# A change to a kernel

A Trainium2 kernel in Tile for eight cores. Each change is traced through the code before it is run; then its result is given, and at the end why.

## The inputs

From the reference program:

~~~python
D_MODEL = 2048
BATCH = 1
SEQ = 256
DEPTH = 2
W_CONV = D_MODEL // 2
HEAD_DIM = 64
N_Q_HEADS = (D_MODEL // 2) // HEAD_DIM
N_KV_HEADS = N_Q_HEADS // 4
GQA_GROUP = N_Q_HEADS // N_KV_HEADS
W_ATT = N_Q_HEADS * HEAD_DIM
W_KV = N_KV_HEADS * HEAD_DIM
W_MIX = W_CONV + W_ATT
IN_SPLITS = [W_CONV, W_CONV, W_CONV, W_ATT, W_KV, W_KV, W_ATT]
W_IN = sum(IN_SPLITS)
CONV_WIDTH = 31
CONV_PAD = CONV_WIDTH // 2
WINDOW = 128
BLK = 128
NUM_BUCKETS = 32
MAX_DISTANCE = 128
PLE_DIM = 256
EPS = 1e-6
NEG = -1e30
kernel_name = "hybrid_conv_swa_parallel_encoder"
_drawn_inputs = setup_float32
def setup_float32(seed: int = 0) -> dict:
    key = jax.random.key(0)
    ks = jax.random.split(key, 16)
    f32 = jnp.float32
    nrm = lambda k, shp, s: (jax.random.normal(k, shp, f32) * s)
    return {
        "x": nrm(ks[0], (BATCH, SEQ, D_MODEL), 1.0),
        "p": nrm(ks[1], (DEPTH, BATCH, SEQ, PLE_DIM), 1.0),
        "norm_g": 1.0 + nrm(ks[2], (DEPTH, D_MODEL), 0.02),
        "w_in": nrm(ks[3], (DEPTH, D_MODEL, W_IN), D_MODEL ** -0.5),
        "conv_w": nrm(ks[4], (DEPTH, CONV_WIDTH, W_CONV), CONV_WIDTH ** -0.5),
        "conv_b": nrm(ks[5], (DEPTH, W_CONV), 0.02),
        "cln_g": 1.0 + nrm(ks[6], (DEPTH, W_CONV), 0.02),
        "cln_b": nrm(ks[7], (DEPTH, W_CONV), 0.02),
        "sink": nrm(ks[8], (DEPTH, N_Q_HEADS), 0.5),
        "rel_bias": nrm(ks[9], (NUM_BUCKETS, N_Q_HEADS), 0.5),
        "w_out": nrm(ks[10], (DEPTH, W_MIX, D_MODEL), W_MIX ** -0.5),
        "w_pe": nrm(ks[11], (DEPTH, PLE_DIM, D_MODEL), PLE_DIM ** -0.5),
        "pe_g": 1.0 + nrm(ks[12], (DEPTH, D_MODEL), 0.02),
        "w_pg": nrm(ks[13], (DEPTH, D_MODEL, D_MODEL), D_MODEL ** -0.5),
        "final_g": 1.0 + nrm(ks[14], (D_MODEL,), 0.02),
    }
def setup_float32(seed=0):
    import zlib
    import numpy as np
    out = dict(_drawn_inputs(seed))
    spreads = {}
    factors = {'norm_g': 6.237,
     'conv_b': 4.911,
     'cln_g': 8.0,
     'cln_b': 8.0,
     'sink': 8.0,
     'pe_g': 23.48,
     'final_g': 7.728}
    for name, (base, spread) in spreads.items():
        noise = np.random.default_rng([zlib.crc32(name.encode()), seed]).standard_normal(out[name].shape)
        drawn = base * np.exp(spread * noise) if base else spread * noise
        out[name] = __import__('jax').numpy.asarray(drawn.astype(out[name].dtype))
    for name, factor in factors.items():
        out[name] = (out[name] * factor).astype(out[name].dtype)
    return out
def setup_inputs():
    return {k: jnp.asarray(v).astype(jnp.bfloat16) for k, v in setup_float32(0).items()}
~~~

## The kernel

This version passes the check below. Parts that the changes do not touch are left out, as marked.

~~~python
import numpy as np
import concourse.bass as bass
from concourse import mybir
from concourse.replica_groups import get_hbm_peer
BF = mybir.dt.bfloat16
F32 = mybir.dt.float32
FH = mybir.dt.float16
ALU = mybir.AluOpType
ACT = mybir.ActivationFunctionType
AX = mybir.AxisListType
ENG = mybir.EngineType
EPS = 1e-6
TAPS = (24, 22)
NEG = -1e30
SEG_OFF = {"val": 0, "glu": 1024, "z": 2048, "q": 3072, "k": 4096, "v": 4352, "bz": 4608}
SLOT = {"glu": 0, "val": 256, "q": 512, "bz": 768, "z": 1024, "k": 1280, "v": 1344}
def input_shard_spec():
    return {}
def _bucket_table():
    rel = np.arange(512) - 255
    half, max_exact = 16, 8
    ret = (rel > 0).astype(np.int32) * half
# ... lines 23 to 32 left out
def kernel(tc, ins, outs):
    with tc.manual_schedule(engines={ENG.PE, ENG.DVE, ENG.Activation, ENG.SP, ENG.Pool}):
        _kernel(tc, ins, outs)
def _kernel(tc, ins, outs):
    nc = tc.nc
    sp = nc.sync
    V, A, P, T = nc.vector, nc.scalar, nc.gpsimd, nc.tensor
    out = outs[0]
    x, p = ins["x"], ins["p"]
    with tc.sbuf_pool(name="sb", bufs=1) as sb, tc.psum_pool(name="ps", bufs=8) as pp, \
            tc.tile_pool(name="dr", bufs=1, space=bass.MemoryType.DRAM) as dr:
        def ps(shape=(128, 512), dtype=F32):
            return pp.tile(list(shape), dtype, name="ps", tag="ps")
        def new(nm, shape, dt=F32, tag=None):
            return sb.tile(list(shape), dt, name=nm, tag=tag or nm)
        pt = new("pt", [128, 4, 256], BF)
        rng = new("rng", [16, 128], BF)
        A.dma_start(out=rng[:], in_=ins["norm_g"][0].rearrange("(k c) -> k c", c=128))
# ... lines 51 to 58 left out
        A.dma_start(out=xh[:, 1, :], in_=x[0, 128:256, bass.ds(aeven * 1024, 1024)])
        L2 = range(2)
# ... lines 61 to 78 left out
        A.activation(out=warm[:], in_=wz[:, 0:1], func=ACT.Tanh)
# ... lines 80 to 84 left out
        V.tensor_copy(out=idb[:], in_=idf[:])
# ... lines 86 to 90 left out
        def load(out_, in_, depth=None):
            d = sp.dma_start(out=out_, in_=in_)
            if depth and len(chain) >= depth:
                tc.add_manual_dep(d.ins, chain[-depth].ins.name,
                                  mybir.DependencyInfo(mybir.DependencyClass.Sync, mybir.DependencyReason.DATA),
                                  reason="bound the loads queued ahead of an exchange")
            chain.append(d)
        win = [new(f"win{l}", [128, 8, 1408], BF, tag=f"win{l}") for l in L2]
        def load_win(l, seg, parts=1, depth=None, only=None):
            w = 64 if seg in "kv" else 256
            src = ins["w_in"][l].rearrange("(k p) c -> p k c", p=128)
            cs = bass.ds(pair * w + SEG_OFF[seg], w)
            n = 8 // parts
            for i in range(parts) if only is None else [only]:
                if l == 0:
                    s_ = src[:, bass.ds(par * 8 + i * n, n), cs]
                else:
                    s_ = ins["w_in"][l].rearrange("(r j p) c -> p r j c", p=128, j=2)[:, i * n:(i + 1) * n, bass.ds(par, 1), cs]
                    s_ = s_.rearrange("p r j c -> p (r j) c")
                load(win[l][:, i * n:(i + 1) * n, SLOT[seg]:SLOT[seg] + w], s_, depth)
# ... lines 111 to 138 left out
        idh = new("idh", [128, 128], FH)
        V.tensor_copy(out=idh[:], in_=idf[:])
        idb2 = new("idb2", [128, 128], BF)
        V.tensor_scalar(out=idb2[:], in0=idf[:], scalar1=0.5, scalar2=None, op0=ALU.mult)
# ... lines 143 to 152 left out
        V.tensor_copy(out=selK[:, 64:128], in_=idb[:, 0:64])
        V.tensor_copy(out=selV[:], in_=idb[:, 64:128])
        with tc.collective(replica_groups=[list(range(8))], shared_outs=shared, sems=39) as cc:
            sems = list(cc.sems)
            def gather(dst, src, repeat="R p f -> S p R f", rearrange=None):
                s = sems.pop(0)
                inc = cc.remote_dma_broadcast_einops(dst[:], src, remote_sem=s, repeat=repeat if not rearrange else None,
                                                     rearrange=rearrange)
                cc.wait_inc(s, inc, acquire=[dst[:]])
            def swap(dst, src):
                s = sems.pop(0)
                for arm in tc.SwitchCoreId([ENG.Pool], n=128):
                    peer = get_hbm_peer(arm.pa)
                    cc.remote_dma(dst[:], src[:], remote_sem=s, pid=peer.peer_pid, routing_id=peer.peer_routing_id,
                                  dma_engine_mask=peer.peer_dma_mask)
                cc.wait_inc(s, 16, acquire=[dst[:]])
            def rsqrt_cols(nm, ssum, n, scale):
                tmp = new(nm + "_t", [128, n])
                V.tensor_scalar(out=tmp[:], in0=ssum, scalar1=scale, scalar2=EPS, op0=ALU.mult, op1=ALU.add)
                dst = new(nm, [128, n])
                P.tensor_tensor(out=dst[:], in0=tmp[:], in1=mhalf[:, 0:n], op=ALU.pow)
                return dst
            def rowcast(bc, src, ident):
                for i in range(src.shape[1]):
                    T.matmul(bc[:, 128 * i:128 * i + 128], lhsT=src[:, i:i + 1].broadcast_to([128, 128]), rhs=ident[:],
                             start=True, stop=True)
            def split2(nm, src, between=None):
                hi, lo = new(nm + "_hi", [128, 2], BF), new(nm + "_lo", [128, 2], BF)
                V.tensor_copy(out=hi[:], in_=src)
                if between:
                    between()
                V.tensor_tensor(out=lo[:], in0=src, in1=hi[:], op=ALU.subtract)
                return hi, lo
            def rowcast2(bc, terms):
                for i in L2:
                    for term in terms:
                        T.matmul(bc[:, 128 * i:128 * i + 128], lhsT=term[:, i:i + 1].broadcast_to([128, 128]), rhs=idb2[:],
                                 start=term is terms[0], stop=term is terms[1])
            def fill(dst, n):
                for _ in range(n):
                    T.matmul(dst[:], lhsT=wz[:, 0:128], rhs=wz[:, 0:dst.shape[1]], start=True, stop=True)
            rp = ps((128, 128), BF)
            T.transpose(rp[:, 0:16], rng[:], idb[0:16, 0:16])
# ... lines 196 to 199 left out
            def x_stat(t):
                junk = new(f"junk{t}", [128, 1024], BF, tag="junk")
                return A.activation(out=junk[:], in_=xh[:, t, :], func=ACT.Square, accum_out=xss[:, t:t + 1])
            x_stat(0)
            for k in range(8):
# ... lines 205 to 207 left out
                if k % 2:
                    A.activation(out=hT[:, k, :], in_=tp[:], func=ACT.Copy, scale=cng[:, k:k + 1])
                else:
                    V.tensor_scalar(out=hT[:, k, :], in0=tp[:], scalar1=cng[:, k:k + 1], scalar2=None, op0=ALU.mult)
            ccw = new("ccw", [128, 62], BF)
            cols = new("cols", [128, 16])
            ccwf = new("ccwf", [128, 62])
            diag = []
            def load_ccw():
                tp = ps((128, 64), BF)
                T.transpose(tp[:, 0:62], rcw[:], idb[0:62, 0:62])
                V.tensor_copy(out=ccw[:], in_=tp[:, 0:62])
                V.tensor_copy(out=ccwf[:], in_=tp[:, 0:62])
            def build_diag(l):
                d = new(f"diag{l}", [128, 31, 128], BF, tag="diag")
                diag.append(d)
                if l == 1:
                    act_taps(1, 0, 15)
                    return
                for a, b in ((0, 8), (8, 16), (16, 24)):
                    diag_taps(0, a, b)
            def act_taps(l, a, b):
                for k in range(a, b):
                    A.activation(out=diag[l][:, k, :], in_=idb[:], func=ACT.Copy, scale=ccwf[:, 31 * l + k:31 * l + k + 1])
            def diag_taps(l, a, b):
                V.tensor_tensor(out=diag[l][:, a:b, :], in0=idb[:].unsqueeze(1).broadcast_to([128, b - a, 128]),
                                in1=ccw[:, 31 * l + a:31 * l + b].unsqueeze(2).broadcast_to([128, b - a, 128]), op=ALU.mult)
            load_ccw()
            build_diag(0)
            gate_x = x_stat(1)
            def load_cols():
                tp = ps((128, 128), BF)
                T.transpose(tp[:], rows[:], idb[:])
                V.tensor_copy(out=cols[:], in_=tp[:, 0:16])
# ... lines 242 to 246 left out
            def side_bias():
                for hh in L2:
                    tp = ps()
                    T.matmul(tp[:], lhsT=rb[:, hh:hh + 1].broadcast_to([33, 128]), rhs=bt[:], start=True, stop=True)
                    ts = new(f"ts{hh}", [128, 512], BF)
                    A.copy(out=ts[:], in_=tp[:])
                    td = dr.tile([128, 512], BF, name=f"td{hh}")
                    tds.append((td, ts))
            def side_store(g):
                gated(lambda: [load(td[:], ts[:]) for td, ts in tds], g)
            def side_read():
                for hh in L2:
                    tt = new(f"toep{hh}", [128, 384], BF)
                    d = tds[hh][0][:]
                    sp.dma_start(out=tt[:], in_=bass.AP(tensor=d.tensor, offset=d.offset + 127, ap=[[511, 128], [1, 384]]))
                    toep.append(tt)
            def load_e():
                load(pt[:], p.rearrange("l b (t p) c -> p (l b t) c", p=128))
                load(wpe[:], ins["w_pe"].rearrange("l (k p) c -> p (l k) c", p=128)[:, :, bass.ds(pid * 256, 256)])
            def load_wo(l_, ks):
                load_sq(wout[l_], ins["w_out"][l_], ks)
            def load_wg(l_, ks):
                load_sq(wpg[l_], ins["w_pg"][l_], ks)
            def load_xo():
                load(xo[:], x[0].rearrange("(t p) c -> p t c", p=128)[:, :, bass.ds(pid * 256, 256)])
            def load_tail():
                sp.dma_start(out=pegr[:], in_=ins["pe_g"][1:2, cs256].broadcast_to([128, 256]))
                sp.dma_start(out=fgr[:], in_=ins["final_g"][cs256].unsqueeze(0).broadcast_to([128, 256]))
            wout = [new("wo0", [128, 16, 256], BF)]
            wpg = [new("wg0", [128, 16, 256], BF)]
            def load_sq(dst, src, order, depth=3):
                for k in order:
                    load(dst[:, k:k + 4, :],
                         src.rearrange("(k p) c -> p k c", p=128)[:, k:k + 4, bass.ds(pid * 256, 256)], depth)
            def gated(fn, inst):
                n = len(chain)
                fn()
                tc.add_manual_dep(chain[n].ins, inst.ins.name,
                                  mybir.DependencyInfo(mybir.DependencyClass.Sync, mybir.DependencyReason.DATA),
                                  reason="keep the DMA queues free for exchanges")
            eT = new("eT", [128, 4, 256], F32)
            pT = new("pT", [128, 4, 256], BF, tag="junk")
# ... lines 289 to 291 left out
            def load_h():
                tp = ps((128, 512), BF)
                for j in L2:
                    for t in L2:
                        T.transpose(tp[:, 256 * j + 128 * t:256 * j + 128 * t + 128], xo[:, t, 128 * j:128 * j + 128], idb[:])
                A.copy(out=h[:].rearrange("p j c -> p (j c)"), in_=tp[:])
            def e_tr(tp, a, b):
                for i in range(a, b):
                    for t in L2:
                        T.transpose(tp[:, 256 * i + 128 * t:256 * i + 128 * t + 128],
                                    pt[:, 2 * (i // 2) + t, 128 * (i % 2):128 * (i % 2) + 128], idb[:])
            est = new("est", [128, 4])
            def e_mm():
                ep = [ps(), ps()]
                for j in L2:
                    for k in L2:
                        T.matmul(ep[0][:, 256 * j:256 * j + 256], lhsT=wpe[:, k, 128 * j:128 * j + 128],
                                 rhs=pT[:, k, :], start=k == 0, stop=k == 1)
                for t in L2:
                    for k in L2:
                        T.matmul(ep[1][:, 256 * t:256 * t + 256], lhsT=pT[:, 2 + k, 128 * t:128 * t + 128],
                                 rhs=wpe[:, 2 + k, :], start=k == 0, stop=k == 1)
                return ep
            def e_out(ep):
                v3 = [e_[:].rearrange("p (j c) -> p j c", j=2) for e_ in ep]
                A.activation(out=esq[:, 0:2, :], in_=v3[0], func=ACT.Square)
                for t in L2:
                    A.activation(out=esq[:, 2 + t, :], in_=ep[1][:, 256 * t:256 * t + 256], func=ACT.Square,
                                 accum_out=est[:, 2 + t:3 + t])
            def e_copy(ep):
                for i, e_ in enumerate(ep):
                    V.tensor_copy(out=eT[:, 2 * i:2 * i + 2, :], in_=e_[:].rearrange("p (j c) -> p j c", j=2))
            def e_stat(estp):
                for t in L2:
                    for j in L2:
                        T.matmul(estp[:, t:t + 1], lhsT=esq[:, j, 128 * t:128 * t + 128],
                                 rhs=onesb[:], start=j == 0, stop=j == 1)
            def e_send(estp):
                g = V.tensor_copy(out=est[:, 0:2], in_=estp)
                gather(est_all, est[:])
                gated(lambda: load_wg(0, (12,)), g)
            def e_rstd(c):
                ess, est_ = new(f"ess{c}", [128, 2]), new(f"est_{c}", [128, 2])
                o = slice(2 * c, 2 * c + 2)
                V.tensor_reduce(out=ess[:], in_=est_all[:, :, o].rearrange("p r f -> p f r"), axis=AX.X, op=ALU.add)
                V.tensor_scalar(out=est_[:], in0=ess[:], scalar1=1.0 / 2048, scalar2=EPS, op0=ALU.mult, op1=ALU.add)
                P.tensor_tensor(out=re[:, o], in0=est_[:], in1=mhalf[:, 0:2], op=ALU.pow)
            pegh = new("pegh", [128, 256])
            def e_scale0(ebc):
                for j in L2:
                    V.scalar_tensor_tensor(out=eh[:, j, :], in0=eT[:, j, :], scalar=cols[:, 6 + j:7 + j],
                                           in1=ebc[:], op0=ALU.mult, op1=ALU.mult)
            def e_scale1():
                V.tensor_scalar(out=pegh[:], in0=pegr[:], scalar1=0.5, scalar2=None, op0=ALU.mult)
                for t in L2:
                    V.scalar_tensor_tensor(out=eh[:, 2 + t, :], in0=eT[:, 2 + t, :], scalar=re[:, 2 + t:3 + t],
                                           in1=pegh[:], op0=ALU.mult, op1=ALU.mult)
            rx = None
            for l in L2:
                def rhs(k, t):
                    if l == 0:
                        return hT[:, k, :]
                    return he[t][:, k, :]
                TS = [None] if l == 0 else [0, 1]
                def part(acc, base, o, t):
                    dst = acc[:, base:base + 256] if t is None else acc[:, base + 128 * t:base + 128 * t + 128]
                    for k in range(8):
                        T.matmul(dst, lhsT=win[l][:, k, o:o + 128], rhs=rhs(k, t), start=k == 0, stop=k == 7)
                def pair_part(acc, s):
                    for t in TS:
                        for c in L2:
                            part(acc, 256 * c, SLOT[s] + 128 * c, t)
                def own(acc):
                    return acc[:, bass.ds(vpar * 256, 256)]
                def theirs(acc):
                    return acc[:, bass.ds(apar, 256)]
                def tile_(nm, dt=F32, w=256, tag=None):
                    return new(nm + str(l), [128, w], dt, tag=tag or nm)
                def msum(nm, acc, recv):
                    s_ = tile_(nm + "m")
                    V.tensor_tensor(out=s_[:], in0=acc, in1=recv, op=ALU.add)
                    return s_
                def mscale(nm, s_, dt=F32, scale=None):
                    o = tile_(nm, dt)
                    if scale is None:
                        V.tensor_tensor(out=o[:], in0=s_[:], in1=rh[:], op=ALU.mult)
                    else:
                        V.scalar_tensor_tensor(out=o[:], in0=s_[:], scalar=scale, in1=rh[:], op0=ALU.mult, op1=ALU.mult)
                    return o
                gl, vl = ps(), ps()
                st1 = [new(f"st1{l}{i}", [128, 256], FH, tag=f"st1{i}") for i in L2]
                st2 = new(f"st2{l}", [128, 2, 256], F32, tag="st2")
                rh = tile_("rh")
                def half_rstd():
                    rbc = ps((128, 256))
                    rowcast2(rbc, split2(f"rx{l}", rx[:, 0:2]))
                    A.copy(out=rh[:], in_=rbc[:])
                if l == 0:
                    side_bias()
                    gated(lambda: load_win(0, "q", 2, None, 0), gate_x)
                    swap(xsr, xss)
                    for k in range(8):
                        for c in L2:
                            T.matmul(gl[:, 256 * c:256 * c + 256], lhsT=win[0][:, k, SLOT["glu"] + 128 * c:SLOT["glu"] + 128 * c + 128],
                                     rhs=hT[:, k, :], start=k + c == 0, stop=k + c == 8)
                    g = A.copy(out=st1[0][:], in_=theirs(gl))
                    swap(xr1[l][0], st1[0])
                    gated(lambda: load_win(0, "q", 2, None, 1), g)
                    act_taps(0, 27, 31)
                    pair_part(vl, "val")
                    xs2 = new("xs2", [128, 2])
                    V.tensor_tensor(out=xs2[:], in0=xss[:], in1=xsr[:], op=ALU.add)
                    rx = rsqrt_cols("rx", xs2[:], 2, 1.0 / 2048)
                    g = A.copy(out=st1[1][:], in_=theirs(vl))
                    swap(xr1[l][1], st1[1])
                    side_store(g)
                    load_win(0, "z", 2)
                    side_read()
                    kv, qq_ = ps((128, 256)), ps()
                    part(kv, 0, SLOT["k"], None)
                    half_rstd()
                    A.copy(out=st2[:, 0, :], in_=kv[:])
                    for k in range(8):
                        for c in L2:
                            T.matmul(qq_[:, 256 * c:256 * c + 256], lhsT=win[0][:, k, SLOT["q"] + 128 * c:SLOT["q"] + 128 * c + 128],
                                     rhs=hT[:, k, :], start=k + c == 0, stop=k + c == 8)
                else:
                    def by_k(acc, s_, t, ks):
                        for k in ks:
                            for c in L2:
                                o = SLOT[s_] + 128 * c
                                T.matmul(acc[:, 256 * c + 128 * t:256 * c + 128 * t + 128], lhsT=win[1][:, k, o:o + 128],
                                         rhs=he[t][:, k, :], start=k + c + t == 0, stop=k + c + t == 9)
# ... lines 425 to 430 left out
                    hss = new("hss", [128, 2])
                    V.tensor_reduce(out=hss[:], in_=hst[:].rearrange("p r f -> p f r"), axis=AX.X, op=ALU.add)
                    rx = rsqrt_cols("rx1", hss[:], 2, 1.0 / 2048)
                    diag_taps(1, 23, 31)
                    by_k(gl, "glu", 1, range(8))
                    g = A.copy(out=st1[0][:], in_=theirs(gl))
                    swap(xr1[l][0], st1[0])
                    gated(lambda: load_win(1, "q", 2, 3, 1), g)
                    by_k(vl, "val", 1, range(8))
                    g = A.copy(out=st1[1][:], in_=theirs(vl))
                    swap(xr1[l][1], st1[1])
                    w1 = new("w1", [128, 32, 256], BF, tag="win0")
                    wout.append(w1[:, 0:16, :])
                    wpg.append(w1[:, 16:32, :])
                    gated(lambda: (load_win(1, "z", 2, 3), load_wo(1, (0,))), g)
                    half_rstd()
                    for t in L2:
                        part(kv, 0, SLOT["k"], t)
                    A.copy(out=st2[:, 0, :], in_=kv[:])
                    for ks in (range(4), range(4, 8)):
                        for t in L2:
# ... lines 452 to 456 left out
                vhm = msum("vh", own(vl), xr1[l][1][:])
                gt = tile_("gt")
                A.activation(out=gt[:], in_=gh[:], func=ACT.Tanh)
                gate_w1 = A.copy(out=st2[:, 1, :], in_=theirs(qq_))
                swap(xr2[l], st2)
                vh = mscale("vh", vhm)
                V.scalar_tensor_tensor(out=apad[:, 15:271], in0=gt[:], scalar=1.0, in1=vh[:], op0=ALU.add, op1=ALU.mult)
                if l == 1:
                    gated(lambda: (load_win(1, "bz", 2, 3), load_wo(1, (4, 8))), gate_w1)
                else:
                    gated(lambda: (load_e(), load_win(0, "bz", 2, 3), load_wo(0, (0,))), gate_w1)
                    load_cols()
                    V.tensor_scalar(out=halfg[:], in0=cols[:, 2:6], scalar1=0.5, scalar2=None, op0=ALU.mult)
                    V.tensor_copy(out=sinkf[:], in_=sink[:])
                cb = cols[:, l:l + 1]
                cps = [ps((128, 128)), ps((128, 128))]
                zl = ps()
                def conv(t, a, b):
                    for k in range(a, b):
                        T.matmul(cps[t][:], lhsT=diag[l][:, k, :],
                                 rhs=apad[:, k + 128 * t:k + 128 * t + 128], start=k == 0, stop=k == 30 and t == 0)
                acc, acc16 = tile_("acc", F32, 128), tile_("acc16", FH, 128)
                def taps(a, b):
                    for k in range(a, b):
                        src, w = apad[:, k + 128:k + 256], ccwf[:, 31 * l + k:31 * l + k + 1]
                        if k == TAPS[l]:
                            V.tensor_scalar(out=acc[:], in0=src, scalar1=w, scalar2=None, op0=ALU.mult)
                        else:
                            V.scalar_tensor_tensor(out=(acc16 if k == 30 else acc)[:], in0=src, scalar=w, in1=acc[:],
                                                   op0=ALU.mult, op1=ALU.add)
                y16, ysq = tile_("y16", FH), tile_("ysq", BF)
                lp = ps((128, 16))
                def y_stats(t):
                    o = slice(128 * t, 128 * t + 128)
                    A.activation(out=y16[:, o], in_=cps[t][:], func=ACT.Identity, bias=cb)
                    A.activation(out=ysq[:, o], in_=cps[t][:], func=ACT.Square, bias=cb)
                def y_mm(t):
                    o = slice(128 * t, 128 * t + 128)
                    T.matmul(lp[:, t:t + 1], lhsT=y16[:, o], rhs=onesk[:], start=True, stop=True)
                    T.matmul(lp[:, 2 + t:3 + t], lhsT=ysq[:, o], rhs=onesk[:], start=True, stop=True)
                conv(0, 0, 31)
                y_stats(0)
                conv(1, 0, 12)
                taps(TAPS[l], 28)
                kvbm = msum("kvb", kv[:], xr2[l][:, 0, :])
                taps(28, 29)
                kvb = mscale("kvb", kvbm, FH, 2.0)
                taps(29, 30)
                qbm = msum("qb", own(qq_), xr2[l][:, 1, :])
                taps(30, 31)
                qb_ = mscale("qb", qbm, FH, 0.25)
                kp, vp = ps((128, 256)), ps((128, 128))
                T.matmul(kp[:], lhsT=selK[:], rhs=kvb[:], start=True, stop=True)
                for kb in L2:
                    T.matmul(vp[:, 64 * kb:64 * kb + 64], lhsT=kvb[:, 128 * kb:128 * kb + 128], rhs=selV[:],
                             start=True, stop=True)
                kz, vz = tile_("kz", FH), tile_("vz", FH, 128)
                A.copy(out=kz[:], in_=kp[:])
                A.copy(out=vz[:], in_=vp[:])
                y_mm(0)
                conv(1, 12, TAPS[l])
                T.matmul(cps[1][:], lhsT=idh[:], rhs=acc16[:], start=False, stop=True)
                y_stats(1)
                sc = [ps(), ps()]
                def scores(hh):
                    for qq in L2:
                        o = sc[hh][:, 256 * qq:256 * qq + 256]
                        T.matmul(o, lhsT=qb_[64 * hh:64 * hh + 64, 128 * qq:128 * qq + 128],
                                 rhs=(kz if hh else kvb)[64 * hh:64 * hh + 64, :], start=True, stop=True)
                e = new(f"e{l}", [128, 4, 256], FH, tag="e")
                den, nm, es = tile_("den", F32, 4), tile_("nm", F32, 4), tile_("es", F32, 4)
                mx, ns = tile_("mx", F32, 4), tile_("ns", F32, 4)
                sb_ = new(f"sb{l}", [128, 4, 256], F32, tag="scb")
                def rowmax(hh, between=None):
                    for qq in L2:
                        i = 2 * hh + qq
                        V.tensor_tensor_reduce(out=sb_[:, i, :], in0=sc[hh][:, 256 * qq:256 * qq + 256],
                                               in1=toep[hh][:, 128 * (1 - qq):128 * (1 - qq) + 256], scale=1.0,
                                               scalar=sinkf[:, 2 * l + hh:2 * l + hh + 1], op0=ALU.add, op1=ALU.max,
                                               accum_out=mx[:, i:i + 1])
                    if between:
                        between()
                    V.tensor_scalar(out=nm[:, 2 * hh:2 * hh + 2], in0=mx[:, 2 * hh:2 * hh + 2], scalar1=-1.0, scalar2=None,
                                    op0=ALU.mult)
                    V.tensor_scalar(out=ns[:, 2 * hh:2 * hh + 2], in0=mx[:, 2 * hh:2 * hh + 2], scalar1=-1.0,
                                    scalar2=sinkf[:, 2 * l + hh:2 * l + hh + 1], op0=ALU.mult, op1=ALU.add)
                def exps(hh):
                    for qq in L2:
                        i = 2 * hh + qq
                        A.activation(out=e[:, i, :], in_=sb_[:, i, :], func=ACT.Exp,
                                     bias=nm[:, i:i + 1], accum_out=den[:, i:i + 1])
                    if hh:
                        A.activation(out=es[:], in_=ns[:], func=ACT.Exp)
                def send_half(nm_, acc, dst):
                    st = tile_(nm_, FH)
                    g = A.copy(out=st[:], in_=theirs(acc))
                    swap(dst, st)
                    return g
                scores(0)
                if l == 0:
                    ptp = ps((128, 1024), BF)
                    e_tr(ptp, 0, 2)
                y_mm(1)
                lst = tile_("lst", F32, 4)
                gate_lst = V.tensor_copy(out=lst[:], in_=lp[:, 0:4])
                gather(lst_all[l], lst[:])
                rowmax(0)
                if l == 0:
                    gated(lambda: load_wo(0, (4, 8, 12)), gate_lst)
                    e_tr(ptp, 2, 4)
                    A.copy(out=pT[:].rearrange("p i c -> p (i c)"), in_=ptp[:])
                else:
                    gated(lambda: (load_wo(1, (12,)), load_wg(1, (0,))), gate_lst)
                scores(1)
                pair_part(zl, "z")
                exps(0)
                ls, rm = tile_("ls", F32, 4), tile_("rm", FH, 4)
                m2, var, var2 = tile_("m2", F32, 2), tile_("var", F32, 2), tile_("var2", F32, 2)
                V.tensor_reduce(out=ls[:], in_=lst_all[l][:].rearrange("p r f -> p f r"), axis=AX.X, op=ALU.add)
                V.tensor_tensor(out=m2[:], in0=ls[:, 0:2], in1=ls[:, 0:2], op=ALU.mult)
                V.tensor_tensor(out=var[:], in0=ls[:, 2:4], in1=m2[:], op=ALU.subtract)
                V.tensor_scalar(out=var2[:], in0=var[:], scalar1=0.0, scalar2=EPS, op0=ALU.max, op1=ALU.add)
                P.tensor_tensor(out=rm[:, 0:2], in0=var2[:], in1=mhalf[:, 0:2], op=ALU.pow)
                g3 = send_half("st3", zl, xr3[l])
                gated(lambda: load_wg(1, (4, 8)) if l else (load_xo(), load_wg(0, (0, 4))), g3)
                rowmax(1, lambda: V.tensor_tensor(out=rm[:, 2:4], in0=ls[:, 0:2], in1=rm[:, 0:2], op=ALU.mult))
                exps(1)
                bl, lbc = ps(), ps()
                bzp = [(c, t) for t in TS for c in L2]
                bzm = [(c, t, k) for c, t in bzp for k in range(8)]
                for i, (c, t, k) in enumerate(bzm):
                    if i == (8 if l else 4):
                        rowcast(lbc, rm, idh)
                    o, w = SLOT["bz"] + 128 * c, 256 if t is None else 128
                    T.matmul(bl[:, 256 * c + 128 * (t or 0):256 * c + 128 * (t or 0) + w], lhsT=win[l][:, k, o:o + 128],
                             rhs=rhs(k, t), start=k == 0, stop=k == 7)
                t1, t2, th, uh = tile_("t1", tag="ghm"), tile_("t2", FH, tag="vhm"), tile_("lnt", FH, tag="gt"), tile_("uh", FH, tag="gh")
                uz, ya, yb = tile_("uz", FH, tag="vh"), tile_("ya", FH), tile_("yb", FH)
                hg, hb = halfg[:, l:l + 1], halfg[:, 2 + l:3 + l]
                prT = new(f"prT{l}", [128, 2, 512], FH, tag="prT")
                tpe = ps((128, 1024), FH)
                for kb in L2:
                    for i in range(4):
                        T.transpose(tpe[:, 512 * kb + 128 * i:512 * kb + 128 * i + 128], e[:, i, 128 * kb:128 * kb + 128], idh[:])
                V.tensor_tensor(out=t1[:], in0=y16[:], in1=lbc[:, 0:256], op=ALU.mult)
                V.tensor_tensor(out=t2[:], in0=t1[:], in1=lbc[:, 256:512], op=ALU.subtract)
                zhm = msum("zh", own(zl), xr3[l][:])
                V.tensor_scalar(out=uh[:], in0=t2[:], scalar1=hg, scalar2=hb, op0=ALU.mult, op1=ALU.add)
                g4 = send_half("st4", bl, xr4[l])
                if l == 0:
                    gated(lambda: load_wg(0, (8,)), g4)
                A.activation(out=th[:], in_=uh[:], func=ACT.Tanh)
                dt_, rc4 = tile_("dt", F32, 4), tile_("rc4", FH, 4)
                V.tensor_tensor(out=dt_[:], in0=den[:], in1=es[:], op=ALU.add)
                zh = mscale("zh", zhm, FH)
                zt = tile_("zt", FH)
                A.activation(out=zt[:], in_=zh[:], func=ACT.Tanh)
                A.copy(out=prT[:, 0, :], in_=tpe[:, 0:512])
                A.copy(out=prT[:, 1, :], in_=tpe[:, 512:1024])
                with nc.allow_low_precision(reason="operand of an fp16 product"):
                    V.reciprocal(out=rc4[:], in_=dt_[:])
                V.tensor_tensor(out=uz[:], in0=uh[:], in1=zh[:], op=ALU.mult)
                ua = tile_("ua", FH)
                V.scalar_tensor_tensor(out=ua[:], in0=th[:], scalar=1.0, in1=uz[:], op0=ALU.add, op1=ALU.mult)
                bhm = msum("bh", own(bl), xr4[l][:])
                def ya_out(t):
                    o = slice(128 * t, 128 * t + 128)
                    V.scalar_tensor_tensor(out=ya[:, o], in0=zt[:, o], scalar=1.0, in1=ua[:, o], op0=ALU.add, op1=ALU.mult)
                    gather(mixA[l][t], ya[:, o])
                ya_out(0)
                bh = mscale("bh", bhm, FH)
                bth = tile_("bt", FH)
                A.activation(out=bth[:], in_=bh[:], func=ACT.Tanh)
                ya_out(1)
                pv, recb = ps((128, 256)), ps((128, 256))
                for hh in L2:
                    for qq in L2:
                        i = 2 * hh + qq
                        T.matmul(recb[64 * hh:64 * hh + 64, 128 * qq:128 * qq + 128],
                                 lhsT=rc4[:, i:i + 1].broadcast_to([128, 64]), rhs=idh[:], start=True, stop=True)
                if l == 0:
                    ep = e_mm()
                else:
                    fill(pv, 4)
                for hh in L2:
                    for kb in L2:
                        T.matmul(pv[64 * hh:64 * hh + 64, :], lhsT=vz[:, 64 * kb:64 * kb + 64],
                                 rhs=prT[:, kb, 256 * hh:256 * hh + 256], start=kb == 0, stop=kb == 1)
                bhr, pb = tile_("bhr", FH, tag="bhm"), tile_("pb", FH)
                V.tensor_tensor(out=bhr[:], in0=bh[:], in1=recb[:], op=ALU.mult)
                V.tensor_tensor(out=pb[:], in0=pv[:], in1=bhr[:], op=ALU.mult)
                for t in L2:
                    o = slice(128 * t, 128 * t + 128)
                    gy = V.scalar_tensor_tensor(out=yb[:, o], in0=bth[:, o], scalar=1.0, in1=pb[:, o], op0=ALU.add, op1=ALU.mult)
                    gather(mixB[l][t], yb[:, o])
                if l:
                    gated(lambda: load_wg(1, (12,)), gy)
                    e_scale1()
                if l == 0:
                    e_out(ep)
                    load_h()
                    build_diag(1)
                wo = [[ps((128, 128)) for j in L2] for t in L2]
                hm16 = [[new(f"hm16{l}{t}{j}", [128, 128], FH, tag=f"hm16{t}{j}") for j in L2] for t in L2]
                hme = [new(f"hme{l}{t}", [128, 2, 128], F32, tag=f"hme{t}") for t in L2]
                fill(wo[0][0], 6 if l else 8)
                def wo_mm(half, t, j):
                    for k in range(8):
                        T.matmul(wo[t][j][:], lhsT=wout[l][:, 8 * half + k, 128 * j:128 * j + 128],
                                 rhs=(mixB if half else mixA)[l][t][:, k, :], start=half + k == 0, stop=half + k == 8)
                for half, t, j in ((0, 0, 0), (0, 0, 1), (0, 1, 0), (1, 0, 0), (1, 0, 1), (0, 1, 1), (1, 1, 0), (1, 1, 1)):
                    wo_mm(half, t, j)
                    if l == 0 and (half, t, j) == (0, 0, 0):
                        estp = ps((128, 2))
                        e_stat(estp[:])
                        e_send(estp[:])
                        e_copy(ep)
                    if half:
                        o = slice(128 * t, 128 * t + 128)
                        last = V.tensor_tensor(out=hm16[t][j][:], in0=wo[t][j][:], in1=h[:, j, o], op=ALU.add)
                        gather(hma[l][t][j], hm16[t][j][:])
                        if l == 0 and (t, j) == (0, 0):
                            e_rstd(0)
                if l == 0:
                    gated(lambda: (load_win(1, "glu", 2, 3), load_win(1, "val", 2, 3, 0)), last)
                    def hme_out(t, j):
                        V.tensor_tensor(out=hme[t][:, j, :], in0=wo[t][j][:], in1=h[:, j, 128 * t:128 * t + 128], op=ALU.add)
                    re_terms = split2("re", re[:, 0:2], lambda: hme_out(0, 0))
                    for t, j in ((0, 1), (1, 0), (1, 1)):
                        hme_out(t, j)
                sqs = [new(f"sq{l}{t}", [128, 2, 128], BF, tag=f"sq{t}") for t in L2]
                stp = ps((128, 2))
                def stat_mm(t):
                    for j in L2:
                        T.matmul(stp[:, t:t + 1], lhsT=sqs[t][:, j, :], rhs=onesb[:], start=j == 0, stop=j == 1)
                def stat1(t):
                    stat_mm(t)
                    if t == 1:
                        hs = new("hs", [128, 2])
                        V.tensor_copy(out=hs[:], in_=stp[:])
                        gather(hst, hs[:])
                def gate(t, done):
                    o = slice(128 * t, 128 * t + 128)
                    wgs = [ps((128, 128)), ps((128, 128))]
                    th = new(f"gth{l}{t}", [128, 2, 128], F32, tag=f"gth0{t}")
                    ge = new(f"ge{l}{t}", [128, 2, 128], F32, tag=f"ge0{t}")
                    for j in L2:
# ... lines 704 to 710 left out
                    for j in L2:
                        for r in range(8):
                            T.matmul(wgs[j][:], lhsT=wpg[l][:, 2 * r + 1, 128 * j:128 * j + 128], rhs=hma[l][t][1][:, r, :],
                                     start=False, stop=r == 7)
                        A.activation(out=th[:, j, :], in_=wgs[j][:], func=ACT.Tanh, scale=0.5)
                    def mul_e(j):
                        V.scalar_tensor_tensor(out=ge[:, j, :], in0=th[:, j, :], scalar=1.0, in1=eh[:, j, o], op0=ALU.add,
                                               op1=ALU.mult)
                    def add_h(j):
                        V.tensor_tensor(out=h[:, j, o], in0=ge[:, j, :], in1=hme[t][:, j, :], op=ALU.add)
                    mul_e(0)
                    add_h(0)
# ... lines 723 to 725 left out
                    done(t, 1)
                    A.activation(out=sqs[t][:], in_=h[:, :, o], func=ACT.Square)
                if l == 0:
                    pays = [new(f"pay{t}", [128, 4, 2, 128], FH) for t in L2]
                    def payload(t, j):
                        src = h[:, j:j + 1, 128 * t:128 * t + 128].broadcast_to([128, 4, 128])
                        if j == 0:
                            A.activation(out=pays[t][:, :, j, :], in_=src, func=ACT.Copy, scale=cols[:, 10:11])
                        else:
                            g = V.tensor_scalar(out=pays[t][:, :, j, :], in0=src, scalar1=cols[:, 11:12], scalar2=None,
                                                op0=ALU.mult)
                        if j == 1:
                            gather(he[t], pays[t][:].rearrange("p a j c -> p (a j) c"), rearrange="R p S f -> S p R f")
                            if t == 0:
                                gated(lambda: (load_win(1, "val", 2, 3, 1), load_tail()), g)
                            else:
                                gated(lambda: (load_win(1, "k", 1, 3), load_win(1, "v", 1, 3), load_win(1, "q", 2, 3, 0)), g)
                    gate(0, payload)
                    e_rstd(1)
# ... lines 745 to 754 left out
                def residual():
                    for t in L2:
                        tp = ps((128, 256), FH)
                        for j in L2:
                            T.transpose(tp[:, 128 * j:128 * j + 128], hm16[t][j][:], idh[:])
                        V.tensor_tensor(out=hme[t][:].rearrange("p j c -> p (j c)"), in0=tp[:], in1=eh[:, 2 + t, :], op=ALU.add)
                def finish_r(t):
                    fsc, tmp, rf = new(f"fsc{t}", [128, 16]), new(f"rft{t}", [128, 1]), new(f"rf{t}", [128, 1])
                    V.tensor_scalar(out=fsc[:], in0=fst[t][:].rearrange("p r f -> p (r f)"), scalar1=1.0 / 2048, scalar2=EPS,
                                    op0=ALU.mult, op1=ALU.add, accum_out=tmp[:])
                    yield
                    P.tensor_tensor(out=rf[:], in0=tmp[:], in1=mhalf[:, 0:1], op=ALU.pow)
                    rfs.append(rf)
                    yield
                def finish_o(t, a, c):
                    o = slice(1024 * a, 1024 * a + 1024)
                    dst = ots[t][:, o].rearrange("p (r j f) -> p r j f", r=4, j=2)[:, :, c, :]
                    src = fin[t][c][:, 4 * a:4 * a + 4, :]
                    if a and (t == 0 or c == 0):
                        A.activation(out=dst, in_=src, func=ACT.Copy, scale=rfs[t][:, 0:1])
                    else:
                        V.tensor_scalar(out=dst, in0=src, scalar1=rfs[t][:, 0:1], scalar2=None, op0=ALU.mult)
                    if c:
                        (A if a else sp).dma_start(out=out[0, 128 * t:128 * t + 128, o], in_=ots[t][:, o])
                def finish(t):
                    for a, c in ((0, 0), (1, 0), (0, 1), (1, 1)):
                        finish_o(t, a, c)
                def gate_mm(t, jin, wgs, c):
                    for r in range(8):
                        T.matmul(wgs[c][:], lhsT=hma[l][t][jin][:, r, :], rhs=wpg[l][:, 2 * r + jin, 128 * c:128 * c + 128],
                                 start=r + jin == 0, stop=r + jin == 8)
                for t in L2:
# ... lines 787 to 791 left out
                    for c in L2:
                        gate_mm(t, 1, wgs, c)
                    ca, cb_ = slice(0, 128), slice(128, 256)
                    def mul_e(o):
                        V.tensor_tensor(out=ge[t][:, o], in0=gth[t][:, o], in1=eh[:, 2 + t, o], op=ALU.mult)
                    def add_h(c, o):
                        V.tensor_tensor(out=ht[t][:, o], in0=ge[t][:, o], in1=hme[t][:, c, :], op=ALU.add)
                    def scale_g(o):
                        V.tensor_tensor(out=fbs[t][:, o], in0=ht[t][:, o], in1=fgr[:, o], op=ALU.mult)
                    for c, o in enumerate((ca, cb_)):
                        A.activation(out=gth[t][:, o], in_=wgs[c][:], func=ACT.Tanh, scale=0.5)
                    mul_e(ca)
                    add_h(0, ca)
                    mul_e(cb_)
                    fin_r = finish_r(0) if t else None
                    if t:
                        next(fin_r)
# ... lines 809 to 814 left out
                    for c, o in enumerate((ca, cb_)):
                        A.activation(out=esq[:, t, o], in_=ht[t][:, o], func=ACT.Square, accum_out=fs[t][:, c:c + 1])
                    gather(fst[t], fs[t][:])
                    gather(fin[t][1], fbs[t][:, cb_])
# ... lines 819 to 822 left out
~~~

## The check

Each version is built for the chip and then run in the instruction-level simulator with its race detector on. The run must end, and the outputs must be finite and agree with the reference within bounds. A version can fail by a data race, a semaphore race, a deadlock, NaN or inf, wrong values, a read of memory that it has not written, or a refusal by the build. The simulator fills memory that was never written with NaN and refuses most reads of bytes that still belong to an earlier tile. Tile gives a tile its slot at its first write; tiles of one tag take their slots in the order in which the code first writes them, while other ready work may be reordered; a deadlock over slots is found when the kernel is built.

## Change 1, to the kernel above

~~~diff
--- before.py
+++ after.py
@@ -527,7 +527,7 @@
                 den, nm, es = tile_("den", F32, 4), tile_("nm", F32, 4), tile_("es", F32, 4)
                 mx, ns = tile_("mx", F32, 4), tile_("ns", F32, 4)
                 sb_ = new(f"sb{l}", [128, 4, 256], F32, tag="scb")
-                def rowmax(hh, between=None):
+                def rowmax(hh, between=None, mid=None):
                     for qq in L2:
                         i = 2 * hh + qq
                         V.tensor_tensor_reduce(out=sb_[:, i, :], in0=sc[hh][:, 256 * qq:256 * qq + 256],
@@ -538,6 +538,8 @@
                         between()
                     V.tensor_scalar(out=nm[:, 2 * hh:2 * hh + 2], in0=mx[:, 2 * hh:2 * hh + 2], scalar1=-1.0, scalar2=None,
                                     op0=ALU.mult)
+                    if mid:
+                        mid()
                     V.tensor_scalar(out=ns[:, 2 * hh:2 * hh + 2], in0=mx[:, 2 * hh:2 * hh + 2], scalar1=-1.0,
                                     scalar2=sinkf[:, 2 * l + hh:2 * l + hh + 1], op0=ALU.mult, op1=ALU.add)
                 def exps(hh):
@@ -545,8 +547,17 @@
                         i = 2 * hh + qq
                         A.activation(out=e[:, i, :], in_=sb_[:, i, :], func=ACT.Exp,
                                      bias=nm[:, i:i + 1], accum_out=den[:, i:i + 1])
-                    if hh:
-                        A.activation(out=es[:], in_=ns[:], func=ACT.Exp)
+                    A.activation(out=es[:, 2 * hh:2 * hh + 2], in_=ns[:, 2 * hh:2 * hh + 2], func=ACT.Exp)
+                dt_, rc4, dg = tile_("dt", F32, 4), tile_("rc4", F32, 4), new(f"dg{l}", [128, 4, 128], FH, tag="dg")
+                def e_den(hh):
+                    o = slice(2 * hh, 2 * hh + 2)
+                    V.tensor_tensor(out=dt_[:, o], in0=den[:, o], in1=es[:, o], op=ALU.add)
+                def e_rec(hh):
+                    o = slice(2 * hh, 2 * hh + 2)
+                    V.reciprocal(out=rc4[:, o], in_=dt_[:, o])
+                def e_diag(hh):
+                    for i in (2 * hh, 2 * hh + 1):
+                        V.tensor_scalar(out=dg[:, i, :], in0=idh[:], scalar1=rc4[:, i:i + 1], scalar2=None, op0=ALU.mult)
                 def send_half(nm_, acc, dst):
                     st = tile_(nm_, FH)
                     g = A.copy(out=st[:], in_=theirs(acc))
@@ -579,7 +590,9 @@
                 P.tensor_tensor(out=rm[:, 0:2], in0=var2[:], in1=mhalf[:, 0:2], op=ALU.pow)
                 g3 = send_half("st3", zl, xr3[l])
                 gated(lambda: load_wg(1, (4, 8)) if l else (load_xo(), load_wg(0, (0, 4))), g3)
-                rowmax(1, lambda: V.tensor_tensor(out=rm[:, 2:4], in0=ls[:, 0:2], in1=rm[:, 0:2], op=ALU.mult))
+                rowmax(1, lambda: (V.tensor_tensor(out=rm[:, 2:4], in0=ls[:, 0:2], in1=rm[:, 0:2], op=ALU.mult), e_den(0)),
+                       lambda: e_rec(0))
+                e_diag(0)
                 exps(1)
                 bl, lbc = ps(), ps()
                 bzp = [(c, t) for t in TS for c in L2]
@@ -594,27 +607,30 @@
                 uz, ya, yb = tile_("uz", FH, tag="vh"), tile_("ya", FH), tile_("yb", FH)
                 hg, hb = halfg[:, l:l + 1], halfg[:, 2 + l:3 + l]
                 prT = new(f"prT{l}", [128, 2, 512], FH, tag="prT")
-                tpe = ps((128, 1024), FH)
-                for kb in L2:
-                    for i in range(4):
-                        T.transpose(tpe[:, 512 * kb + 128 * i:512 * kb + 128 * i + 128], e[:, i, 128 * kb:128 * kb + 128], idh[:])
+                tpe = [ps(), ps()]
                 V.tensor_tensor(out=t1[:], in0=y16[:], in1=lbc[:, 0:256], op=ALU.mult)
                 V.tensor_tensor(out=t2[:], in0=t1[:], in1=lbc[:, 256:512], op=ALU.subtract)
+                e_den(1)
                 zhm = msum("zh", own(zl), xr3[l][:])
+                e_rec(1)
                 V.tensor_scalar(out=uh[:], in0=t2[:], scalar1=hg, scalar2=hb, op0=ALU.mult, op1=ALU.add)
+                e_diag(1)
+                for hh in L2:
+                    for kb in L2:
+                        for i in (2 * hh, 2 * hh + 1):
+                            T.matmul(tpe[kb][:, 128 * i:128 * i + 128], lhsT=e[:, i, 128 * kb:128 * kb + 128], rhs=dg[:, i, :],
+                                     start=True, stop=True)
+                if l == 1:
+                    A.activation(out=th[:], in_=uh[:], func=ACT.Tanh)
                 g4 = send_half("st4", bl, xr4[l])
                 if l == 0:
                     gated(lambda: load_wg(0, (8,)), g4)
-                A.activation(out=th[:], in_=uh[:], func=ACT.Tanh)
-                dt_, rc4 = tile_("dt", F32, 4), tile_("rc4", FH, 4)
-                V.tensor_tensor(out=dt_[:], in0=den[:], in1=es[:], op=ALU.add)
+                    A.activation(out=th[:], in_=uh[:], func=ACT.Tanh)
                 zh = mscale("zh", zhm, FH)
                 zt = tile_("zt", FH)
                 A.activation(out=zt[:], in_=zh[:], func=ACT.Tanh)
-                A.copy(out=prT[:, 0, :], in_=tpe[:, 0:512])
-                A.copy(out=prT[:, 1, :], in_=tpe[:, 512:1024])
-                with nc.allow_low_precision(reason="operand of an fp16 product"):
-                    V.reciprocal(out=rc4[:], in_=dt_[:])
+                for kb in L2:
+                    A.copy(out=prT[:, kb, :], in_=tpe[kb][:])
                 V.tensor_tensor(out=uz[:], in0=uh[:], in1=zh[:], op=ALU.mult)
                 ua = tile_("ua", FH)
                 V.scalar_tensor_tensor(out=ua[:], in0=th[:], scalar=1.0, in1=uz[:], op0=ALU.add, op1=ALU.mult)
@@ -628,12 +644,7 @@
                 bth = tile_("bt", FH)
                 A.activation(out=bth[:], in_=bh[:], func=ACT.Tanh)
                 ya_out(1)
-                pv, recb = ps((128, 256)), ps((128, 256))
-                for hh in L2:
-                    for qq in L2:
-                        i = 2 * hh + qq
-                        T.matmul(recb[64 * hh:64 * hh + 64, 128 * qq:128 * qq + 128],
-                                 lhsT=rc4[:, i:i + 1].broadcast_to([128, 64]), rhs=idh[:], start=True, stop=True)
+                pv = ps((128, 256))
                 if l == 0:
                     ep = e_mm()
                 else:
@@ -642,9 +653,8 @@
                     for kb in L2:
                         T.matmul(pv[64 * hh:64 * hh + 64, :], lhsT=vz[:, 64 * kb:64 * kb + 64],
                                  rhs=prT[:, kb, 256 * hh:256 * hh + 256], start=kb == 0, stop=kb == 1)
-                bhr, pb = tile_("bhr", FH, tag="bhm"), tile_("pb", FH)
-                V.tensor_tensor(out=bhr[:], in0=bh[:], in1=recb[:], op=ALU.mult)
-                V.tensor_tensor(out=pb[:], in0=pv[:], in1=bhr[:], op=ALU.mult)
+                pb = tile_("pb", FH)
+                V.tensor_tensor(out=pb[:], in0=pv[:], in1=bh[:], op=ALU.mult)
                 for t in L2:
                     o = slice(128 * t, 128 * t + 128)
                     gy = V.scalar_tensor_tensor(out=yb[:, o], in0=bth[:, o], scalar=1.0, in1=pb[:, o], op0=ALU.add, op1=ALU.mult)
~~~

### Trace

1. The hunks, in order.
 - `rowmax` gains `mid`, called between `nm` and `ns`.
 - `exps` now writes `es` in halves, once per `hh`, not all four columns after `hh == 1`.
 - `dt_`, `rc4` (now F32) and new `dg` [128,4,128] FH, tag "dg", plus `e_den`, `e_rec`, `e_diag`.
 - `rowmax(1, ...)` also runs `e_den(0)` and `e_rec(0)`; `e_diag(0)` follows it.
 - `tpe` becomes two F32 banks, filled by matmuls against `dg`; `e_den(1)`, `e_rec(1)`, `e_diag(1)` go among the V work. The `th` activation moves before `st4` for l = 1. The old `dt_`, low-precision reciprocal and transposes go.
 - `recb` and its four matmuls go.
 - `bhr` goes; `pb` is `pv * bh`.

2. Algebra of the new product. `T.matmul(tpe[kb][:, 128*i:...], lhsT=e[:, i, 128*kb:...], rhs=dg[:, i, :])` gives out[key, q] = sum over q' of e[q', key]·dg[q', q]. `dg[:, i, :]` is `idh` with row q' scaled by rc4[q', i], so out = e[q, key]·rc4[q, i]: the transposed and normalised probability. First trip: hh=0, kb=0, i=0, columns 0:128 of bank 0. Middle: hh=0, kb=1, i=1, columns 128:256 of bank 1. Last: hh=1, kb=1, i=3, columns 384:512. All eight blocks are covered once. `prT[:, kb, 256*hh:...]` then reads i = 2hh, 2hh+1, as before.

3. Does dropping `recb` lose a factor? The old `recb[64hh.., 128qq..]` held rc4 column 2hh+qq at query q. The product over keys is linear in that factor, and `pv` now already contains it. `pb = pv * bh` equals the old `pv * (bh * recb)` up to rounding, and no factor is applied twice.

4. Range in fp16. `mx` starts its max from `sinkf`, so the largest of the scores and the sink gives exp(0) = 1, and `den + es` is at least about 1. It is at most about 257, so rc4 lies between 1/257 and 1, normal in fp16. Off-diagonal entries are 0 times a finite number, hence 0. Values of `prT` are at most about 1. No overflow arises, and rounding is comparable with the old fp16 rc4.

5. Who writes each half before it is read? `rowmax(0)` writes `nm[:, 0:2]` and `ns[:, 0:2]`; `exps(0)`, written later, reads both and writes `den[:, 0:2]`, `es[:, 0:2]`. `e_den(0)` sits in `rowmax(1)`, after `exps(0)`. `e_rec(0)` reads `dt_[:, 0:2]`, `e_diag(0)` reads rc4 columns 0 and 1. `rowmax(1)` writes `ns[:, 2:4]` after `mid`; `exps(1)` follows; `e_den(1)`, `e_rec(1)`, `e_diag(1)` use columns 2:4. Every column is written under the same name before its read. V-to-V reads such as rc4 as a pointer scalar right after the reciprocal are the stale-read case the Trainium skill's VectorE page warns of; these are tracked tile accesses, for which Tile generates the semaphore.

6. Can the engines wait in a ring? V: `e_den(0)` waits for ACT's `exps(0)`, which precedes `st3` on ACT and needs only `rowmax(0)`, earlier on V. ACT's `exps(1)` needs `rowmax(1)`, whose `e_rec(0)` needs only `exps(0)`. PE: the `tpe` matmuls wait for `e_diag(1)`, which follows `zhm` and `uh` on V. Those need `lbc` and `zl`, both issued on PE before `tpe`, and the peer's `st3`, which in its layer stands behind one of the new waits, that of `exps(0)` for `ns[:, 0:2]`, and this needs only `rowmax(0)`. The chain runs one way.

7. For l = 1, `th` precedes the `st4` copy. ACT then holds `st4` until `uh`, which waits for `xr3`. The peer's `st3` is issued by its ACT before its own `th`, so both cores supply each other's `xr3` first; `xr4` is awaited later by `bhm`. No cross-core cycle. Layer 0 keeps `st4`, then the gated load, then `th`. Sends keep their order and the popping of `sems` does not change.

8. PSUM slots, eight banks. l = 0, first-write order backwards from `tpe[0]`: `lbc`, `bl`, `zl`, `sc[1]`, `ptp`, `sc[0]`, `lp`, `vp`. By the strictest rotation `tpe[0]` follows `vp` and `tpe[1]` follows `lp`; `vp` ends with the `vz` copy, `lp` with the `lst` copy, both far earlier. Next come `ep[0]`, `ep[1]`, `pv`, over `sc[0]`, `ptp`, `sc[1]`, all done by then. For l = 1, `tpe` follows `kp` and `vp`, then `pv` at its `fill`. One bank is added and `recb` is taken away, so the later tiles keep their place in the count. Does the earlier claim hold up `wo`? `tpe` is released by two ACT copies that read only `tpe`, and nothing that stands before them on ACT needs `wo`. No hold.

9. Written bits. Each tile is 512 fp32 = 2048 bytes, one bank. Four single-matmul groups share it with `start=True`; the PSUM page of the Trainium skill says such a start clears bits, not data, over the bank, so finished blocks stay readable and nothing accumulates. PE writes and ACT reads of that bank are ordered by Tile's dependence on the tile.

10. Legality. `e`, `dg` are fp16 in SBUF, out is F32 PSUM. `e_diag`: fp32 [128,1] scalar, fp16 tensor. `pb` has one PSUM input. `V.reciprocal` writes F32, so the removed low-precision permission is not needed. All partitions start at 0.

11. Tags. "dg", "e", "rc4", "dt", "es" have one buffer: layer 1 writes follow layer 0's last readers, which need nothing from layer 1. "bhm" loses a user; "gt" for `th` keeps its order. SBUF grows by 1024 bytes for `dg`; the total cannot be formed because several allocations are left out.

12. Weighing. No step reaches a failure. The riskiest new access is the `tpe` matmul reading `dg[:, 3, :]`, closed by `e_diag(1)` after `e_rec(1)`, `e_den(1)` and `exps(1)`. The residue is unseen SBUF space. The forecast is a pass.

Verdict before the run: it passes the check (chance of passing: 90 in 100).

### Result

The version passed the check.

## Why change 1 passed

A near version read memory that it had not written, or went out of bounds:

~~~text
concourse.bass_interp.WorkerFailure: Worker process crashed during simulation: 1 (exit code 1), 2 (exit code 1), 3 (exit code 1), 4 (exit code 1), 5 (exit code 1), 6 (exit code 1), 7 (exit code 1)
Worker 1 raised RuntimeError: Attempt to read data for sbuf tensor dg0_1046 (id: 129) accessed memory that's uninitialized
(The other workers' errors are in this exception's `raised`, and on stderr.)
~~~

From that version to this one:

~~~diff
--- before.py
+++ after.py
@@ -609,9 +609,4 @@
                 prT = new(f"prT{l}", [128, 2, 512], FH, tag="prT")
                 tpe = [ps(), ps()]
-                for hh in L2:
-                    for kb in L2:
-                        for i in (2 * hh, 2 * hh + 1):
-                            T.matmul(tpe[kb][:, 128 * i:128 * i + 128], lhsT=e[:, i, 128 * kb:128 * kb + 128], rhs=dg[:, i, :],
-                                     start=True, stop=True)
                 V.tensor_tensor(out=t1[:], in0=y16[:], in1=lbc[:, 0:256], op=ALU.mult)
                 V.tensor_tensor(out=t2[:], in0=t1[:], in1=lbc[:, 256:512], op=ALU.subtract)
@@ -621,4 +616,9 @@
                 V.tensor_scalar(out=uh[:], in0=t2[:], scalar1=hg, scalar2=hb, op0=ALU.mult, op1=ALU.add)
                 e_diag(1)
+                for hh in L2:
+                    for kb in L2:
+                        for i in (2 * hh, 2 * hh + 1):
+                            T.matmul(tpe[kb][:, 128 * i:128 * i + 128], lhsT=e[:, i, 128 * kb:128 * kb + 128], rhs=dg[:, i, :],
+                                     start=True, stop=True)
                 if l == 1:
                     A.activation(out=th[:], in_=uh[:], func=ACT.Tanh)
~~~

The place most easily broken is the moving operand of the new products: `rhs=dg[:, i, :]`. `dg` is filled in two halves, `e_diag(0)` for i = 0, 1 and `e_diag(1)` for i = 2, 3, and dependences follow the order in which the code writes the instructions. The passing version writes the matmul loop after `e_diag(1)`, so each of the four blocks `dg[:, 0..3, :]` that the eight matmuls read has an earlier writer to wait for.

In the near version the same loop stands just after `tpe = [ps(), ps()]`, ahead of `e_den(1)`, `e_rec(1)` and `e_diag(1)`. For hh = 0 the reads find `e_diag(0)`; for hh = 1 the reads of `dg[:, 2, :]` and `dg[:, 3, :]` have no earlier writer, so nothing makes PE wait. The message names `dg0_1046`, layer 0's `dg`, as uninitialized; it does not name the reading instruction, likely the i = 2 matmul. Layer 0 is the first to write tag "dg", so its second half still holds the simulator's fill.

The deciding rule, that a read waits only for writes already traced, comes from Tile's tracking of tile accesses; the message confirms the unwritten read.

On a chip. No chip run of this version is shown, and a pass in the simulator leaves that open.

The trace in hindsight. The forecast was right. Step 5 decided it by following both halves from `exps` to `e_diag`, and step 12 named `dg[:, 3, :]` with `e_diag(1)` as the closing line.

Step 8 holds on a recount. `lp` is first written by `y_mm(0)`, after `kp` and `vp`, so in layer 0, by the strictest rotation, `tpe[0]` and `tpe[1]` follow `vp` and `lp`, and `ep[0]`, `ep[1]`, `pv`, written in that order, follow `sc[0]`, `ptp`, `sc[1]`.

Step 5 is false in "rc4 as a pointer scalar right after the reciprocal". The `ns` instruction stands between `e_rec(0)` and `e_diag(0)`, and the `uh` instruction between `e_rec(1)` and `e_diag(1)`, so neither read directly follows its reciprocal. The verdict does not turn on this, since Tile orders the tracked accesses either way.

Step 11 rested on left-out allocations; the result settles the SBUF space and the rotation of slots for this build.

To carry over. When a tile is filled in halves and a matmul loop reads all of it, check that the loop is written after the last half's writer, since a read placed earlier has nothing to wait for.
